# A change to a kernel

A Trainium2 kernel in raw Bass. Each change is traced through the code before it is run; then its result is given, and at the end why.

## The inputs

From the reference program:

~~~python
D_MODEL = 1024
BATCH = 1
SEQ = 1024
DEPTH = 2
DEC_BATCH = 8
DEC_SEQ = 16
PAST_LEN = 512
CHUNK = 64
Q_BLOCK = 128
HEAD_DIM = 64
N_HEADS = D_MODEL // 128
BR_W = N_HEADS * HEAD_DIM
H_A = N_HEADS
HD_A = HEAD_DIM
FORGET_BIAS = 3.0
H_B = N_HEADS
KV_B = max(1, N_HEADS // 4)
G_B = H_B // KV_B
HD_B = HEAD_DIM
WINDOW_B = 128
H_C = N_HEADS
NOPE_C = HEAD_DIM
ROPE_C = HEAD_DIM // 2
VHD_C = HEAD_DIM
Q_RANK = (3 * D_MODEL) // 8
KV_RANK = D_MODEL // 4
ROPE_THETA = 10000.0
LN_EPS = 1e-5
RMS_EPS = 1e-6
ALPHA = (2 * DEPTH) ** 0.25
BETA = (8 * DEPTH) ** -0.25
IN_SIZES = (BR_W, BR_W, BR_W, H_A, BR_W,
            H_B * HD_B, KV_B * HD_B, KV_B * HD_B, BR_W,
            Q_RANK, KV_RANK, ROPE_C, H_C * VHD_C,
            3 * D_MODEL)
IN_OFFSETS = tuple(int(o) for o in np.cumsum(IN_SIZES)[:-1])
N_IN = int(sum(IN_SIZES))
F32 = jnp.float32
kernel_name = 'hybrid_fox_swa_mla_streaming_step'
_drawn_inputs = setup_inputs
def setup_inputs(seed: int = 0) -> dict:
    key = jax.random.key(seed)
    ks = jax.random.split(key, 23)
    nrm = lambda k, shape, s: jax.random.normal(k, shape, F32) * s
    wb = min(WINDOW_B, PAST_LEN)
    return {
        'x_prompt': nrm(ks[0], (BATCH, SEQ, D_MODEL), 1.0),
        'x_sample': nrm(ks[1], (DEC_BATCH, DEC_SEQ, D_MODEL), 1.0),
        'cache_a_k': nrm(ks[2], (DEPTH, DEC_BATCH, PAST_LEN, H_A, HD_A), 1.0),
        'cache_a_v': nrm(ks[3], (DEPTH, DEC_BATCH, PAST_LEN, H_A, HD_A), 1.0),
        'cache_a_logf': jax.nn.log_sigmoid(FORGET_BIAS + nrm(ks[4], (DEPTH, DEC_BATCH, PAST_LEN, H_A), 1.0)),
        'cache_b_k': nrm(ks[5], (DEPTH, DEC_BATCH, wb, KV_B, HD_B), 1.0),
        'cache_b_v': nrm(ks[6], (DEPTH, DEC_BATCH, wb, KV_B, HD_B), 1.0),
        'cache_c_kv': nrm(ks[7], (DEPTH, DEC_BATCH, PAST_LEN, KV_RANK), 1.0),
        'cache_c_pe': nrm(ks[8], (DEPTH, DEC_BATCH, PAST_LEN, ROPE_C), 1.0),
        'ln_in_g': 1.0 + nrm(ks[9], (D_MODEL,), 0.02),
        'ln_in_b': nrm(ks[10], (D_MODEL,), 0.02),
        'w_in': nrm(ks[11], (DEPTH, D_MODEL, N_IN), D_MODEL ** -0.5),
        'b_f': FORGET_BIAS + nrm(ks[12], (DEPTH, H_A), 0.1),
        'w_uq': nrm(ks[13], (DEPTH, Q_RANK, H_C, NOPE_C + ROPE_C), Q_RANK ** -0.5),
        'w_uk': nrm(ks[14], (DEPTH, KV_RANK, H_C, NOPE_C), KV_RANK ** -0.5),
        'w_uv': nrm(ks[15], (DEPTH, KV_RANK, H_C, VHD_C), KV_RANK ** -0.5),
        'q_norm_g': 1.0 + nrm(ks[16], (DEPTH, Q_RANK), 0.02),
        'kv_norm_g': 1.0 + nrm(ks[17], (DEPTH, KV_RANK), 0.02),
        'sinks': nrm(ks[18], (DEPTH, H_B), 0.5),
        'w_br': nrm(ks[19], (DEPTH, 3, BR_W, D_MODEL), BETA * BR_W ** -0.5),
        'w_o': nrm(ks[20], (DEPTH, D_MODEL, D_MODEL), BETA * D_MODEL ** -0.5),
        'ln_g': 1.0 + nrm(ks[21], (DEPTH, D_MODEL), 0.02),
        'ln_b': nrm(ks[22], (DEPTH, D_MODEL), 0.02),
    }
def setup_inputs(seed=0):
    import zlib
    import numpy as np
    out = dict(_drawn_inputs(seed))
    spreads = {}
    factors = {'cache_a_k': 5.262,
     'cache_a_v': 4.029,
     'cache_a_logf': 8.0,
     'cache_c_kv': 8.0,
     'cache_c_pe': 8.0,
     'ln_in_g': 2.835,
     'ln_in_b': 2.719,
     'w_uq': 7.647,
     'w_uk': 8.0,
     'w_uv': 6.214,
     'q_norm_g': 8.0,
     'kv_norm_g': 2.956,
     'sinks': 29.176}
    for name, (base, spread) in spreads.items():
        noise = np.random.default_rng([zlib.crc32(name.encode()), seed]).standard_normal(out[name].shape)
        drawn = base * np.exp(spread * noise) if base else spread * noise
        out[name] = jnp.asarray(drawn.astype(out[name].dtype))
    for name, factor in factors.items():
        out[name] = (out[name] * factor).astype(out[name].dtype)
    return out
~~~

## The kernel

This version passes the check below. Parts that the changes do not touch are left out, as marked.

~~~python
from contextlib import ExitStack
import numpy as np
import concourse.bass as bass
from concourse import mybir
F32 = mybir.dt.float32
F32R = mybir.dt.float32r
BF16 = mybir.dt.bfloat16
ALU = mybir.AluOpType
ACT = mybir.ActivationFunctionType
AXX = mybir.AxisListType.X
ds = bass.ds
P = 128
D = 1024
DEPTH = 2
SEQ = 1024
NB, TS, PAST = 8, 16, 512
NT = SEQ // P + 1
PT = SEQ // P
TOK = NT * P
H, HD = 8, 64
# ... lines 21 to 23 left out
RP = 32
QR, KR = 384, 256
DC = HD + RP
# ... lines 27 to 30 left out
KT = D // P
# ... lines 32 to 63 left out
class Chain:
    def __init__(self, eng, sem, base=0):
        self.eng, self.sem, self.base, self.n = eng, sem, base, 0
    def link(self, ins):
        ins.then_inc(self.sem, 1)
        self.n += 1
        self.eng.wait_ge(self.sem, self.base + self.n)
class Phase:
    def __init__(self, nc, name):
        self.nc, self.name, self.ctx, self.sems = nc, name, ExitStack(), []
    def sb(self, name, shape, dt=F32):
        return self.ctx.enter_context(self.nc.sbuf_tensor(f"{self.name}_{name}", shape, dt))
    def ps(self, name, shape):
        return self.ctx.enter_context(self.nc.psum_tensor(f"{self.name}_{name}", shape, F32))
    def sem(self, name):
        s = self.nc.alloc_semaphore(f"{self.name}_{name}")
        self.sems.append(s)
        return s
# ... lines 82 to 87 left out
def rows(t):
    return slice(t * P, (t + 1) * P)
def load_constants(nc, C, T):
    ph = Phase(nc, "const")
    loaded = ph.sem("loaded")
    made = ph.sem("made")
    masks = ph.sb("masks", [P, 4 * P + TS])
    with nc.Block() as block:
        @block.sync
        def _(sp):
            for to, of in ((C["ident"][:], T["c_ident"]), (C["tri"][:], T["c_tri"]),
                           (masks[:, 0:P], T["c_mask_a"]), (masks[:, P:3 * P], T["c_mask_b"]),
                           (masks[:, 3 * P:4 * P], T["c_mask_c"]), (masks[:, 4 * P:], T["c_mask_o"])):
                sp.dma_start(to, of).then_inc(loaded, 16)
            sp.wait_ge(loaded, 16 * 6)
        @block.vector
        def _(dve):
# ... lines 105 to 107 left out
            dve.wait_ge(loaded, 16 * 6)
# ... lines 109 to 115 left out
def input_norm(nc, C, T):
    ph = Phase(nc, "norm")
    N = 4
    x = ph.sb("x", [P, N, D])
# ... lines 120 to 126 stand in the diff
    xs, ys = (T[n].rearrange("b t d -> (b t) d") for n in ("x_sample", "y_sample"))
    with nc.Block() as block:
        @block.sync
        def _(sp):
            for t in range(NT):
# ... lines 132 to 137 stand in the diff
                act.wait_ge(normed, t + 1)
                act.dma_start(xout[rows(t)] if t < PT else ys, x[:, t % N, :]).then_inc(x_stored[t % N], 16)
            act.dma_start(gb[:, 0, :], T["ln_in_g"].unsqueeze(0).to_broadcast([P, D])).then_inc(gb_loaded, 16)
            act.dma_start(gb[:, 1, :], T["ln_in_b"].unsqueeze(0).to_broadcast([P, D])).then_inc(gb_loaded, 16)
# ... lines 142 to 151 left out
        def _(dve):
            ch = Chain(dve, chain)
            dve.wait_ge(gb_loaded, 32)
            for t in range(NT):
                dve.wait_ge(x_loaded[t % N], 16 * (t // N + 1))
# ... lines 157 to 169 left out
CHUNKS = [
# ... lines 171 to 174 left out
    ("bv_ckv", [(O_BV, 128), (O_CKV, KR + RP), (O_AF, H)]),
]
NCH = len(CHUNKS)
WIDTH = [sum(w for _, w in parts) for _, parts in CHUNKS]
# ... lines 179 to 185 stand in the diff
    out = ph.sb("out", [P, 3, 512])
    sig = ph.sb("sig", [P, 3, 512])
    tmp = ph.sb("tmp", [P, 512])
    ss = ph.sb("ss", [P, 4])
    gq = ph.sb("gq", [P, QR])
    gkv = ph.sb("gkv", [P, KR])
    XA = EARLIEST
    xrow = C["early"]
    flat = C["early"][:].rearrange("p k n -> p (k n)")
    rope = flat[:, 0:NT * 128].rearrange("p (t c) -> p t c", t=NT)
    ropec = flat[:, NT * 128:NT * 192].rearrange("p (t c) -> p t c", t=NT)
    graw = [C["early"][:, half, :].rearrange("p (k n) -> p k n", k=KT // 2) for half in range(2)]
    gw_loaded, gw_hi, gw_lo = ph.sem("gw_loaded"), ph.sem("gw_hi"), ph.sem("gw_lo")
    x_loaded, x_taken = ph.ring("x_loaded", XA), ph.sem("x_taken")
    xt_made, xh_made, xl_made = ph.sem("xt_made"), ph.sem("xh_made"), ph.sem("xl_made")
    tabs = ph.sem("tabs")
    raw_loaded = ph.ring("raw_loaded", 4)
    wh_made, w_ready = ph.sem("wh_made"), ph.ring("w_ready", 2)
# ... lines 204 to 207 left out
    chain, achain = ph.sem("chain"), ph.sem("achain")
    w_src = T["w_in"].rearrange("l (kt p) n -> l p kt n", p=P)
    def stores_before(c, j):
        if c > NCH - 2:
            return 3 * (NCH - 2) + 2 * 3 * (c - (NCH - 2))
        return 3 * c
# ... lines 214 to 227 stand in the diff
                sp.wait_ge(w_ready[(c - 1) % 2], KT * ((c - 1) // 2) + 2 * q + 2)
                load(sp, c, q)
            for q in range(4):
                load_ahead(1, q)
            for c in range(NCH):
                if c in (1, 2):
                    half = c - 1
                    sp.dma_start(graw[half], w_src[l, :, 4 * half:4 * half + 4, O_GATE:O_GATE + GW]).then_inc(gw_loaded, 16)
# ... lines 236 to 239 left out
                for t in range(NT):
                    sp.wait_ge(out_ready[c % 2], NT * (c // 2) + t + 1)
                    for a, b, to in STORES[CHUNKS[c][0]]:
                        sp.dma_start(to(T, S, l, t), out[:, t % 3, a:b]).then_inc(out_stored[t % 3], 16)
                    if t % 2 == 1 and c + 2 < NCH:
# ... lines 245 to 260 stand in the diff
            pool.wait_ge(x_taken, 2 * NT)
            for half in range(2):
                hi, lo = (C["gw0"][:, r, 4 * half:4 * half + 4] for r in range(2))
                pool.wait_ge(gw_loaded, 16 * (half + 1))
                nc.gpsimd.tensor_copy(hi, graw[half]).then_inc(gw_hi, 1)
                pool.wait_ge(gw_hi, half + 1)
                nc.gpsimd.tensor_tensor(lo, graw[half], hi.bitcast(F32), ALU.subtract).then_inc(gw_lo, 1)
            pool.wait_ge(gw_lo, 2)
# ... lines 269 to 275 stand in the diff
                        pe.wait_ge(xl_made, n - 3)
                    for j in range(4):
                        kt = 4 * g + j
# ... lines 279 to 289 stand in the diff
                    mm = nc.tensor.matmul(bank, lo, wh[:, u, kt, 0:w], start=False, stop=kt == KT - 1)
                mm.then_inc(acc_ready, 1)
            def chunk(k, u, w=512):
# ... lines 293 to 304 stand in the diff
                chunk(i, 1)
                chunk(i + 1, 0)
            chunk(NCH // 2 - 1, 1)
            chunk(NCH // 2, 0, WIDTH[-1])
        @block.scalar
        def _(act):
            def x_high(t):
                for g in range(2):
                    n = 2 * t + g
                    act.wait_ge(x_taken, n + 1)
# ... lines 315 to 328 stand in the diff
                for t in range(NT):
                    j = t % 3
                    bank = acc[:, 4 * u + t % 4, :]
                    n_st = stores_before(c, j) + (t // 3) * (len(STORES[kind]))
# ... lines 333 to 335 left out
                    if kind in ("aq", "ak", "av"):
                        nc.scalar.activation(out[:, j, :], bank, ACT.Copy,
# ... lines 338 to 349 left out
                    if c == 0 and t + XA < NT:
                        x_high(t + XA)
                    if t < KT and c + 1 < NCH:
                        split_hi(act, c + 1, 1 - u, t, WIDTH[c + 1])
        @block.vector
        def _(dve):
            ch = Chain(dve, chain)
            def x_low(t):
                for g in range(2):
                    n = 2 * t + g
                    dve.wait_ge(xh_made, n + 1)
# ... lines 361 to 370 stand in the diff
                for t in range(NT):
                    j = t % 3
                    bank = acc[:, 4 * u + t % 4, :]
                    n_st = stores_before(c, j) + (t // 3) * (len(STORES[kind]))
# ... lines 375 to 404 left out
                    if c == 0 and t + XA < NT:
                        x_low(t + XA)
                    if t < KT and c + 1 < NCH:
# ... lines 408 to 411 left out
def rotate(nc, ch, tmp, out, x, table):
    _, heads, width = x.shape
# ... lines 414 to 422 left out
def _tile_of(prompt, sample, merge_p, merge_s):
    def at(T, S, l, t):
# ... lines 425 to 444 left out
def latent_keys(nc, C, T, S, l):
    ph = Phase(nc, "lat")
# ... lines 447 to 471 left out
    wq_loaded, wkv_loaded, rope_loaded, chain = (ph.sem(n) for n in ("wq_loaded", "wkv_loaded", "rope_loaded", "chain"))
# ... lines 473 to 482 left out
        ph.sem(n) for n in ("q_taken", "q_out", "k_taken", "k_out", "v_out"))
    stored, first_loaded = ph.ring("stored", 2), ph.sem("first_loaded")
    HQ = H // 2
    ckv, cpe = T["p_c_kv"].rearrange("l b s r -> l (b s) r"), T["p_c_pe"].rearrange("l b s r -> l (b s) r")
    with nc.Block() as block:
        @block.sync
        def _(sp):
            def load(t):
# ... lines 491 to 494 left out
                sp.dma_start(ql[:, u, :], S["ql"][rows(t)]).then_inc(rows_loaded[u], 16)
# ... lines 496 to 499 left out
            sp.dma_start(bf[:], T["b_f"][ds(l, 1), :].to_broadcast([P, H])).then_inc(bf_loaded, 16)
# ... lines 501 to 504 left out
            for i in range(RING):
                src = first_rows[i % 2].rearrange("(t p) c -> p t c", p=P)
                sp.dma_start(C["row"][:, i, :, 0:HD], src[:, :, i // 2 * HD:i // 2 * HD + HD]).then_inc(first_loaded, 16)
            for t in range(EARLY_FILLS):
                sp.wait_ge(g_taken, t + 1)
                sp.dma_start(S["gates"][rows(t), 0:GW], gout[:, t, :]).then_inc(g_stored, 16)
            win = ("l b s h d -> l b s (h d)")
            for name, of in (("k", S["kb"]), ("v", S["vb"])):
                sp.dma_start(T[f"p_b_{name}"].rearrange(win)[l, 0], of[(PT - 1) * P:PT * P]).then_inc(f_stored, 16)
                sp.dma_start(T[f"s_b_{name}"].rearrange(win)[l, :, 0:P - TS],
                             T[f"cache_b_{name}"].rearrange(win)[l, :, TS:P]).then_inc(f_stored, 16)
                sp.dma_start(T[f"s_b_{name}"].rearrange(win)[l, :, P - TS:P],
                             of[PT * P:TOK].rearrange("(b t) c -> b t c", b=NB)).then_inc(f_stored, 16)
# ... lines 518 to 520 left out
            for t in range(NT):
# ... lines 522 to 524 left out
                sp.dma_start(S["qc"][rows(t)], qo[:, u].rearrange("p h d -> p (h d)")).then_inc(stored[u], 16)
                if t < PT:
                    sp.wait_ge(k_taken, t + 1)
                    sp.wait_ge(v_out, t + 1)
                    sp.dma_start(S["kc"][rows(t)], ko[:, u].rearrange("p h d -> p (h d)")).then_inc(stored[u], 16)
                    sp.dma_start(S["vc"][rows(t)], vo[:, u, :]).then_inc(stored[u], 16)
# ... lines 531 to 536 left out
            sp.wait_ge(first_loaded, 16 * RING)
        @block.tensor
        def _(pe):
            def turn(t):
                u = t % RS
                pe.wait_ge(rows_loaded[u], 48 * (t // RS + 1) if t < PT else 48 * (t // RS) + 16)
                if t >= 1:
                    pe.wait_ge(ql_made, t)
                    pe.wait_ge(kl_made, t)
                if t == 3:
                    pe.wait_ge(sums_kept, 1)
                for k in range(QR // P):
                    mm = nc.tensor.transpose(tq[:, k * P:(k + 1) * P], ql[:, u, k * P:(k + 1) * P], C["ident"][:])
                if t < PT:
                    for k in range(KR // P):
                        mm = nc.tensor.transpose(tk[:, k * P:(k + 1) * P], kl[:, u, k * P:(k + 1) * P], C["ident"][:])
                mm.then_inc(t_made, 1)
# ... lines 554 to 567 left out
            for t in range(EARLY_FILLS):
                for k in range(KT):
                    hi, lo = (x[:, k, rows(t)] for x in (C["xh"], C["xl"]))
                    wh, wl = (C["gw0"][:, r, k, :] for r in range(2))
# ... lines 572 to 607 left out
        def _(act):
# ... lines 609 to 611 left out
            def take_turned(t):
                act.wait_ge(t_made, t + 1)
                nc.scalar.activation(qth[:, t % 2], tq[:, 0:QR].rearrange("p (k n) -> p k n", n=P), ACT.Copy).then_inc(qh_made, 1)
# ... lines 615 to 623 left out
            for raw, hi, lo in splits[:KQ]:
                nc.scalar.activation(hi, raw, ACT.Copy).then_inc(w_hi, 1)
# ... lines 626 to 628 left out
            for raw, hi, lo in splits[KQ:]:
                nc.scalar.activation(hi, raw, ACT.Copy).then_inc(w_hi, 1)
# ... lines 631 to 634 left out
            for t in range(NT):
# ... lines 636 to 639 left out
                nc.scalar.activation(qo[:, u, :, 0:HD].rearrange("p (g h) d -> p g h d", g=2),
                                     aq[:, 2 * u:2 * u + 2, 0:HQ * DC].rearrange("p g (h d) -> p g h d", h=HQ)[:, :, :, 0:HD],
                                     ACT.Copy, scale=SCALE_C).then_inc(q_taken, 1)
                if t + 1 < NT:
                    take_turned(t + 1)
                if t < PT:
                    act.wait_ge(kv_made, t + 1)
                    nc.scalar.activation(ko[:, u, :, 0:HD], heads_of(ak[:], H), ACT.Copy).then_inc(k_taken, 1)
        @block.vector
        def _(dve):
# ... lines 650 to 663 left out
            for i, (raw, hi, lo) in enumerate(splits):
# ... lines 665 to 667 left out
                nc.vector.tensor_tensor(lo, raw, hi.bitcast(F32), ALU.subtract).then_inc(w_lo, 1)
# ... lines 669 to 697 left out
RING = 4
# ... lines 699 to 736 left out
def prompt_attention(nc, C, T, S, l):
    ph = Phase(nc, "att")
    order = attention_order()
    EM = DC
    qt, kt = ph.sb("qt", [EM, 2, 2, SEQ]), ph.sb("kt", [EM, 2, 2, SEQ])
    row = C["row"]
# ... lines 743 to 751 left out
    row_loaded, early_loaded = ph.ring("row_loaded", RING), ph.sem("early_loaded")
    vs_loaded, sink_loaded = ph.ring("vs_loaded", 2), ph.sem("sink_loaded")
    ones_ready, extra_ready, chain = ph.sem("ones_ready"), ph.sem("extra_ready"), ph.sem("chain")
# ... lines 755 to 777 left out
    def bank_free(eng, g):
        if g >= 2:
            eng.wait_ge(tr_taken[g % 2], g // 2)
    def copied(eng, g):
        eng.wait_ge(tr_taken[g % 2], g // 2 + 1)
# ... lines 783 to 786 left out
    def row_ready(eng, n, x, u):
        i = load_of[n, x, u]
        if i >= RING:
            eng.wait_ge(row_loaded[i % RING], 16 * (i // RING))
    with nc.Block() as block:
        @block.sync
        def _(sp):
            def load_row(i):
# ... lines 795 to 797 left out
                sp.wait_ge(tr_made, prep_of(*loads[i - RING], 1) + 1)
                src = S["q" + kind][0:SEQ] if x == "q" else {
# ... lines 800 to 802 left out
                sp.dma_start(row[:, i % RING, :, 0:w], src.rearrange("(t p) c -> p t c", p=P)[:, :, h * w:(h + 1) * w])\
                    .then_inc(row_loaded[i % RING], 16)
            def load_vs(n):
# ... lines 806 to 809 left out
                if kind == "b":
                    src = S["vb"][0:SEQ].rearrange("(t p) c -> p t c", p=P)[:, :, pair // 2 * HD:pair // 2 * HD + HD]
                    sp.dma_start(v[:, n % 2, :, 0:HD], src).then_inc(vs_loaded[n % 2], 16)
                else:
                    src = (T["p_a_v"].rearrange("l b (t p) h d -> l p (b t) (h d)", p=P)[l] if kind == "a" else
# ... lines 815 to 829 left out
            sp.dma_start(C["early"][:], w_br_tiles(T, l)[:, 0:EARLIEST, :]).then_inc(early_loaded, 16)
# ... lines 831 to 856 left out
        def _(pool):
# ... lines 858 to 870 left out
        def _(pe):
# ... lines 872 to 904 left out
            def turn(n, m):
                kind = UNITS[n][0]
                pe.wait_ge(exp_ready, sub(n, m) + 1)
                for g, js in zip(groups["turn", n, m], copied_groups(kind, m // 2)):
                    bank_free(pe, g)
                    for j in js:
                        mm = nc.tensor.transpose(tr[:, g % 2, (j % 4) * P:(j % 4 + 1) * P], p[:, m % 2, j * P:(j + 1) * P],
                                                 C["ident"][:])
                    mm.then_inc(tr_made, 1)
# ... lines 914 to 935 left out
            def fill(n, t):
# ... lines 937 to 940 left out
                wh, wl = gate_weights(n)
# ... lines 942 to 956 left out
        def _(act):
# ... lines 958 to 968 left out
            def turn(n, m):
                if len(groups["turn", n, m]) == 2:
                    g = groups["turn", n, m][0]
                    act.wait_ge(tr_made, g + 1)
                    nc.scalar.activation(pt[:, m % 2, 0:512], tr[:, g % 2, :], ACT.Copy).then_inc(tr_taken[g % 2], 1)
# ... lines 974 to 989 left out
        def _(dve):
# ... lines 991 to 1010 left out
            def turn(n, m):
                kind, a = UNITS[n][0], m // 2
                g, js = groups["turn", n, m][-1], copied_groups(kind, a)[-1]
                dve.wait_ge(tr_made, g + 1)
                nc.vector.tensor_copy(pt[:, m % 2, js[0] * P:(js[-1] + 1) * P], tr[:, g % 2, 0:len(js) * P])\
                    .then_inc(tr_taken[g % 2], 1)
                if m % 2:
                    i, both = PT * n + a, slice((m - 1) % 4, m % 4 + 1)
                    if a == 0:
                        dve.wait_ge(vs_loaded[n % 2], 32 * (n // 2 + 1))
                    if i >= 1:
                        dve.wait_ge(tr_made, groups["gate", (i - 1) // PT, (i - 1) % PT][0] + 1)
                    dve.wait_ge(exp_ready, sub(n, m) + 1)
                    ch.link(nc.vector.reciprocal(stat[:, both, 2:3], stat[:, both, 1:2]))
                    nc.vector.tensor_tensor(heads_of(sgr[:], 2), heads_of(sg[:, n % 2, a, :], 2),
                                            stat[:, both, 2:3].to_broadcast([P, 2, HD]), ALU.mult).then_inc(sgr_ready, 1)
# ... lines 1027 to 1048 left out
def stream_attention(nc, C, T, S, l):
    ph = Phase(nc, "str")
    U, UC, KB, NK = 2, 3, PAST // P, PAST
# ... lines 1052 to 1081 left out
        ph.sem(n) for n in ("const_f", "const_c", "sel_loaded", "gate_ab", "gate_c", "sink_loaded"))
# ... lines 1083 to 1085 left out
        ph.sem(n) for n in ("zeroed", "lf_ready", "sel_ready", "lfo_ready", "sink_set"))
# ... lines 1087 to 1093 left out
    chain, end_made, res_ready, stored, early_loaded = (
        ph.sem(n) for n in ("chain", "end_made", "res_ready", "stored", "early_loaded"))
# ... lines 1096 to 1106 left out
    with nc.Block() as block:
        @block.sync
        def _(sp):
# ... lines 1110 to 1138 left out
            sp.dma_start(qpc[:], q3[:, :, HD:DC]).then_inc(rows_c, 16)
# ... lines 1140 to 1154 left out
            sp.dma_start(C["early2"][:], w_br_tiles(T, l)[:, EARLIEST:EARLY, :]).then_inc(early_loaded, 16)
# ... lines 1156 to 1169 left out
        def _(pool):
# ... lines 1171 to 1180 left out
        def _(pe):
            def turn(bank, tile, n):
                for j in range(n):
                    mm = nc.tensor.transpose(bank[:, j * P:(j + 1) * P], tile[:, j * P:(j + 1) * P], ident)
                return mm
            pe.wait_ge(rows_a, 32)
            turn(ssa[:, 0:512], qoa, 4).then_inc(pre_made, 1)
            turn(ssa[:, 512:1024], koa, 4).then_inc(pre_made, 1)
            pe.wait_ge(rows_c, 64)
            turn(ssc[:, 0:512], qoc, 4).then_inc(pre_made, 1)
# ... lines 1191 to 1221 left out
            turn(ssb, qob, 4).then_inc(pre_made, 1)
# ... lines 1223 to 1266 left out
            def turn_own(p, at, made):
                nc.tensor.transpose(tr1[0:TS, 0:P], p[:, at:at + TS], ident).then_inc(made, 1)
# ... lines 1269 to 1350 left out
        def _(act):
            def const(sem, to, of):
                act.dma_start(to, of).then_inc(sem, 16)
# ... lines 1354 to 1372 left out
            nc.scalar.activation(qtc[:].rearrange("p g n -> p (g n)"), ssc[:, 0:512], ACT.Copy).then_inc(act_pre, 1)
# ... lines 1374 to 1377 left out
            nc.scalar.activation(*heads_pe(tr0, 0), ACT.Copy).then_inc(act_pre, 1)
            act.wait_ge(pre_made, 7)
            nc.scalar.activation(fsplit[:, 0:NK], ssa[:, 0:NK], ACT.Copy, scale=-1.0).then_inc(act_pre, 1)
            act.wait_ge(pre_made, 8)
            nc.scalar.activation(fsplit[:, NK:], ssa[:, NK:NK + P], ACT.Copy, scale=-1.0).then_inc(act_pre, 1)
# ... lines 1383 to 1386 left out
            nc.scalar.activation(*absorbed(0, 0, ssc[:, 0:512]), ACT.Copy).then_inc(act_pre, 1)
            act.wait_ge(pre_made, 10)
            nc.scalar.activation(*absorbed(1, 0, tr0[:]), ACT.Copy).then_inc(act_pre, 1)
            act.wait_ge(pre_made, 12)
            nc.scalar.activation(ktob[:], oo[:, 0:P], ACT.Copy).then_inc(act_pre, 1)
# ... lines 1392 to 1402 left out
            def take(n, to):
                act.wait_ge(tr0_made, n)
                nc.scalar.activation(to, tr0[:], ACT.Copy).then_inc(tr0_taken, 1)
# ... lines 1406 to 1417 left out
        def _(dve):
# ... lines 1419 to 1506 left out
            out_c(NB - 1)
            dve.wait_ge(gate_c, 16)
            dve.wait_ge(end_made, 1)
# ... lines 1510 to 1515 stand in the diff
    return T["w_br"].rearrange("l n (k p) d -> l p (n k) d", p=P)[l]
def w_o_tiles(T, l):
    return T["w_o"].rearrange("l (k p) d -> l p k d", p=P)[l]
def up_projection(nc, C, T, S, l):
    ph = Phase(nc, "up")
    KB = 3 * BR // P
    wh = ph.sb("wh", [P, KB, D], F32R)
    wl = ph.sb("wl", [P, KB, D], F32R)
    raw = ph.sb("raw", [P, 3, D])
# ... lines 1525 to 1527 left out
    gates = ph.sb("gates", [P, 2, 3, D])
    mix = ph.sb("mix", [P, 2, D])
# ... lines 1530 to 1532 left out
    raw_loaded = ph.ring("raw_loaded", 3)
    early_loaded = ph.sem("early_loaded")
    wh_made, wl_made = ph.sem("wh_made"), ph.sem("wl_made")
    brt_loaded, gates_loaded = ph.ring("brt_loaded", 2), ph.ring("gates_loaded", 2)
    tr_made, bh_made, bl_made = ph.sem("tr_made"), ph.sem("bh_made"), ph.sem("bl_made")
    up_made, up_taken, chain = ph.sem("up_made"), ph.sem("up_taken"), ph.sem("chain")
    stored = ph.ring("stored", 2)
    w_src = w_br_tiles(T, l)
    AHEAD = ((0, 1), (2,))
    def raw_tile(k):
        return early_tile(C, k) if k < EARLY else raw[:, (k - EARLY) % 3, :]
    def channels(tile, t, g):
        return tile[:, t % 2, 4 * g:4 * g + 4, :].rearrange("p k n -> p (k n)")
    with nc.Block() as block:
        @block.sync
        def _(sp):
# ... lines 1549 to 1564 left out
            for k in range(EARLY, KB):
                if k >= EARLY + 3:
                    sp.wait_ge(wl_made, k - 2)
                sp.dma_start(raw_tile(k), w_src[:, k, :]).then_inc(raw_loaded[(k - EARLY) % 3], 16)
                if k == EARLY + 2:
                    load_gates(0)
            for t in range(1, NT):
                load_channels(t)
                load_gates(t)
                if t == 1:
                    sp.dma_start(C["early"][:], w_o_tiles(T, l)[:, 0:EARLIEST, :]).then_inc(early_loaded, 16)
                    sp.dma_start(C["early2"][:], w_o_tiles(T, l)[:, EARLIEST:EARLY, :]).then_inc(early_loaded, 16)
            sp.wait_ge(early_loaded, 32)
        @block.tensor
        def _(pe):
            def turn(branches):
                pe.wait_ge(brt_loaded[PT % 2], 16 * (PT // 2) + 48)
                for g in branches:
                    if g == 2:
                        pe.wait_ge(bl_made, 3 * PT + 1)
                    for j in range(4):
                        mm = nc.tensor.transpose(tr[:, g % 2, j * P:(j + 1) * P], brt[:, PT % 2, 4 * g + j, :],
                                                 C["ident"][:])
                    mm.then_inc(tr_made, 1)
            for t in range(NT):
                u = t % 2
                pe.wait_ge(bl_made, 3 * (t + 1))
                for n in range(3):
                    for half in range(2):
# ... lines 1594 to 1596 left out
                        if t == 0 and half == 0:
                            pe.wait_ge(wl_made, 4 * (n + 1))
# ... lines 1599 to 1608 left out
        def _(act):
# ... lines 1610 to 1620 left out
            for k in range(KB):
                if k >= EARLY:
                    act.wait_ge(raw_loaded[(k - EARLY) % 3], 16 * ((k - EARLY) // 3 + 1))
                nc.scalar.activation(wh[:, k, :], raw_tile(k), ACT.Copy).then_inc(wh_made, 1)
            for t in range(NT):
# ... lines 1626 to 1628 left out
                act.dma_start(S["mix"][rows(t)], mix[:, t % 2, :]).then_inc(stored[t % 2], 16)
# ... lines 1630 to 1632 left out
        def _(dve):
# ... lines 1634 to 1640 left out
            for k in range(KB):
                dve.wait_ge(wh_made, k + 1)
                nc.vector.tensor_tensor(wl[:, k, :], raw_tile(k), wh[:, k, :].bitcast(F32), ALU.subtract)\
                    .then_inc(wl_made, 1)
# ... lines 1645 to 1666 left out
def output_projection(nc, C, T, S, l):
    ph = Phase(nc, "out")
    wh = ph.sb("wh", [P, KT, D], F32R)
    wl = ph.sb("wl", [P, KT, D], F32R)
    raw = ph.sb("raw", [P, KT - EARLY, D])
    mix = ph.sb("mix", [P, 2, D])
    mh = ph.sb("mh", [P, 2, KT, P], F32R)
    ml = ph.sb("ml", [P, 2, KT, P], F32R)
    x = ph.sb("x", [P, 3, D])
    gb = ph.sb("gb", [P, 2, D])
    st = ph.sb("st", [P, 2, 6])
    mv = ph.sb("mv", [P, 2, 4])
    tr = ph.ps("tr", [P, 2, 512])
    acc = ph.ps("acc", [P, 4, 512])
    gb_loaded, raw_loaded = ph.sem("gb_loaded"), ph.sem("raw_loaded")
    wh_made, wl_made = ph.sem("wh_made"), ph.sem("wl_made")
# ... lines 1683 to 1689 stand in the diff
        return early_tile(C, k) if k < EARLY else raw[:, k - EARLY, :]
    def x_rows(t):
        return T["y_prompt"][0][rows(t)] if t < PT else T["y_sample"].rearrange("b t d -> (b t) d")
    with nc.Block() as block:
        @block.sync
        def _(sp):
            def load_mix(t):
                if t >= 2:
                    sp.wait_ge(tr_made, 2 * (t - 1))
                sp.dma_start(mix[:, t % 2, :], S["mix"][rows(t)]).then_inc(mix_loaded[t % 2], 16)
            def load_x(t):
                if t >= 3:
                    sp.wait_ge(x_stored[t % 3], 16 * (t // 3))
                sp.dma_start(x[:, t % 3, :], x_rows(t)).then_inc(x_loaded[t % 3], 16)
            load_mix(0)
            for k in range(EARLY, KT):
                sp.dma_start(raw_tile(k), w_src[:, k, :]).then_inc(raw_loaded, 16)
            load_mix(1)
            load_x(0)
            sp.dma_start(gb[:, 0, :], T["ln_g"][ds(l, 1), :].to_broadcast([P, D])).then_inc(gb_loaded, 16)
            sp.dma_start(gb[:, 1, :], T["ln_b"][ds(l, 1), :].to_broadcast([P, D])).then_inc(gb_loaded, 16)
            for t in range(1, NT):
# ... lines 1712 to 1717 stand in the diff
                u = t % 2
                pe.wait_ge(mix_loaded[u], 16 * (t // 2 + 1))
                for g in range(2):
                    n = 2 * t + g
                    if n >= 2:
                        pe.wait_ge(ml_made, n - 1)
                    for j in range(4):
                        k = 4 * g + j
                        mm = nc.tensor.transpose(tr[:, n % 2, j * P:(j + 1) * P], mix[:, u, k * P:(k + 1) * P],
                                                 C["ident"][:])
                    mm.then_inc(tr_made, 1)
            turn(0)
            for t in range(NT):
                u = t % 2
                pe.wait_ge(ml_made, 2 * (t + 1))
                for half in range(2):
                    a = 2 * u + half
                    if half == 1 and t + 1 < NT:
                        turn(t + 1)
                    if t >= 2:
                        pe.wait_ge(y_taken, 2 * (t - 2) + half + 1)
                    cols = slice(512 * half, 512 * half + 512)
                    for k in range(KT):
                        if t == 0 and half == 0:
                            pe.wait_ge(wl_made, k + 1)
                        nc.tensor.matmul(acc[:, a, :], mh[:, u, k, :], wh[:, k, cols], start=k == 0, stop=False)
                        nc.tensor.matmul(acc[:, a, :], mh[:, u, k, :], wl[:, k, cols], start=False, stop=False)
                        mm = nc.tensor.matmul(acc[:, a, :], ml[:, u, k, :], wh[:, k, cols], start=False, stop=k == KT - 1)
                    mm.then_inc(y_made, 1)
        @block.scalar
        def _(act):
            def turned(t):
                for g in range(2):
                    n = 2 * t + g
                    act.wait_ge(tr_made, n + 1)
                    nc.scalar.activation(mh[:, t % 2, 4 * g:4 * g + 4, :].rearrange("p k n -> p (k n)"), tr[:, n % 2, :],
                                         ACT.Copy, scale=0.5).then_inc(mh_made, 1)
# ... lines 1755 to 1758 left out
            for k in range(KT):
                if k == EARLY:
                    act.wait_ge(raw_loaded, 16 * (KT - EARLY))
                nc.scalar.activation(wh[:, k, :], raw_tile(k), ACT.Copy).then_inc(wh_made, 1)
# ... lines 1763 to 1774 left out
        def _(dve):
# ... lines 1776 to 1785 left out
            for k in range(KT):
                dve.wait_ge(wh_made, k + 1)
                nc.vector.tensor_tensor(wl[:, k, :], raw_tile(k), wh[:, k, :].bitcast(F32), ALU.subtract)\
                    .then_inc(wl_made, 1)
            dve.wait_ge(gb_loaded, 32)
            for t in range(NT):
                u = t % 2
                xt = x[:, t % 3, :]
                dve.wait_ge(x_loaded[t % 3], 16 * (t // 3 + 1))
                for half in range(2):
                    if half == 1 and t + 1 < NT:
                        turned(t + 1)
                    dve.wait_ge(y_made, 2 * t + half + 1)
                    cols = slice(512 * half, 512 * half + 512)
                    nc.vector.scalar_tensor_tensor(out=xt[:, cols], in0=xt[:, cols], scalar=ALPHA,
                                                   in1=acc[:, 2 * u + half, :], op0=ALU.mult, op1=ALU.add)\
                        .then_inc(y_taken, 1)
                dve.wait_ge(y_taken, 2 * (t + 1))
                norm_rows(nc, dve, ch, xt, gb, st, mv[:, u, :], var_ready, std_ready, t, normed)
    ph.end()
_INS = ["x_prompt", "x_sample", "cache_a_k", "cache_a_v", "cache_a_logf", "cache_b_k", "cache_b_v",
        "cache_c_kv", "cache_c_pe", "ln_in_g", "ln_in_b", "w_in", "b_f", "w_uq", "w_uk", "w_uv",
        "q_norm_g", "kv_norm_g", "sinks", "w_br", "w_o", "ln_g", "ln_b"]
_OUTS = [("y_prompt", (1, SEQ, D)), ("y_sample", (NB, TS, D)),
         ("p_a_k", (DEPTH, 1, SEQ, H, HD)), ("p_a_v", (DEPTH, 1, SEQ, H, HD)), ("p_a_logf", (DEPTH, 1, SEQ, H)),
         ("p_b_k", (DEPTH, 1, P, KVB, HD)), ("p_b_v", (DEPTH, 1, P, KVB, HD)),
         ("p_c_kv", (DEPTH, 1, SEQ, KR)), ("p_c_pe", (DEPTH, 1, SEQ, RP)),
         ("s_a_k", (DEPTH, NB, TS, H, HD)), ("s_a_v", (DEPTH, NB, TS, H, HD)), ("s_a_logf", (DEPTH, NB, TS, H)),
         ("s_b_k", (DEPTH, NB, P, KVB, HD)), ("s_b_v", (DEPTH, NB, P, KVB, HD)),
         ("s_c_kv", (DEPTH, NB, TS, KR)), ("s_c_pe", (DEPTH, NB, TS, RP))]
_SCRATCH = [("gates", 3 * D), ("qa", BR), ("qb", BR), ("sg0", BR), ("sg1", BR), ("sg2", BR), ("ql", QR),
            ("kb", KVB * HD), ("vb", KVB * HD), ("qc", H * DC), ("kc", H * DC), ("vc", BR),
            ("br0", BR), ("br1", BR), ("br2", BR), ("mix", D)]
def build(nc, T):
    S = {name: nc.dram_tensor(f"scratch_{name}", (TOK, w), F32, kind="Internal").ap() for name, w in _SCRATCH}
    S["brt"] = nc.dram_tensor("scratch_brt", (3 * BR, SEQ), F32, kind="Internal").ap()
    with ExitStack() as ctx:
        def keep(name, shape, dt=F32):
            return ctx.enter_context(nc.sbuf_tensor(f"keep_{name}", shape, dt))
        C = {"ident": keep("ident", [P, P]), "tri": keep("tri", [P, P]), "ident16": keep("ident16", [P, P], BF16),
             "mask_a": keep("mask_a", [P, P], BF16), "mask_b": keep("mask_b", [P, 2 * P], BF16),
             "mask_c": keep("mask_c", [P, P], BF16),
# ... lines 1828 to 1850 stand in the diff
    nc = _bacc.Bacc("TRN2", target_bir_lowering=False, num_devices=1)
    arrays, T = {}, {}
    given = {name: inputs[name] for name in _INS}
    given.update(host_constants())
# ... lines 1855 to 1865 left out
        T[name] = nc.dram_tensor(f"in_{name}", a.shape, mybir.dt.from_np(a.dtype), kind="ExternalInput").ap()
    for name, shape in _OUTS:
        T[name] = nc.dram_tensor(f"out_{name}", shape, F32, kind="ExternalOutput").ap()
    build(nc, T)
    r = _run(nc, [arrays], core_ids=[0])
    return tuple(r.results[0][f"out_{name}"] for name, _ in _OUTS)
~~~

## The check

Each version is built for the chip and then run in the instruction-level simulator with its race detector on. The run must end, and the outputs must be finite and agree with the reference within bounds. A version can fail by a data race, a semaphore race, a deadlock, NaN or inf, wrong values, a read of memory that it has not written, or a refusal by the build. The simulator fills memory that was never written with NaN and refuses most reads of bytes that still belong to an earlier tile.

## Change 1, to the kernel above

~~~diff
--- before.py
+++ after.py
@@ -120,7 +120,7 @@
     gb = ph.sb("gb", [P, 2, D])
     st = ph.sb("st", [P, 2, 6])
     mv = ph.sb("mv", [P, 2, 4])
-    gb_loaded, chain = ph.sem("gb_loaded"), ph.sem("chain")
+    gb_loaded, chain, first_loaded = ph.sem("gb_loaded"), ph.sem("chain"), ph.sem("first_loaded")
     x_loaded, x_stored = ph.ring("x_loaded", N), ph.ring("x_stored", N)
     var_ready, std_ready, normed = ph.sem("var_ready"), ph.sem("std_ready"), ph.sem("normed")
     xin, xout = T["x_prompt"][0], T["y_prompt"][0]
@@ -132,6 +132,10 @@
                 if t >= N:
                     sp.wait_ge(x_stored[t % N], 16 * (t // N))
                 sp.dma_start(x[:, t % N, :], xin[rows(t)] if t < PT else xs).then_inc(x_loaded[t % N], 16)
+            load_first_weights(sp, C, T, 0, first_loaded)
+            for t in range(EARLIEST):
+                load_first_rows(sp, C, T, t, first_loaded)
+            sp.wait_ge(first_loaded, 16 * (1 + EARLIEST))
         @block.scalar
         def _(act):
             def store(t):
@@ -179,7 +183,8 @@
 def projections(nc, C, T, S, l):
     ph = Phase(nc, "proj")
     xh, xl = C["xh"], C["xl"]
-    raw = ph.sb("raw", [P, 4, 2, 512])
+    raw_last = ph.sb("raw_last", [P, 2, 512])
+    raw = [C["early2"][:, q, :].rearrange("p (h n) -> p h n", h=2) for q in range(FIRST_Q)] + [raw_last]
     wh = ph.sb("wh", [P, 2, KT, 512], F32R)
     wl = ph.sb("wl", [P, 2, KT, 512], F32R)
     acc = ph.ps("acc", [P, 8, 512])
@@ -214,14 +219,13 @@
     def load(eng, c, q):
         at = 0
         for col, w in CHUNKS[c][1]:
-            eng.dma_start(raw[:, q, :, at:at + w], w_src[l, :, 2 * q:2 * q + 2, ds(col, w)]).then_inc(raw_loaded[q], 16)
+            eng.dma_start(raw[q][:, :, at:at + w], w_src[l, :, 2 * q:2 * q + 2, ds(col, w)]).then_inc(raw_loaded[q], 16)
             at += w
     with nc.Block() as block:
         @block.sync
         def _(sp):
-            for t in range(NT):
-                if t >= XA:
-                    sp.wait_ge(x_taken, 2 * (t - XA + 1))
+            for t in range(XA, NT):
+                sp.wait_ge(x_taken, 2 * (t - XA + 1))
                 src = T["y_prompt"][0][rows(t)] if t < PT else T["y_sample"].rearrange("b t d -> (b t) d")
                 sp.dma_start(xrow[:, t % XA, :], src).then_inc(x_loaded[t % XA], 16)
             def load_ahead(c, q):
@@ -245,16 +249,18 @@
                         load_ahead(c + 2, t // 2)
             for j in range(3):
                 sp.wait_ge(out_stored[j], 16 * (stores_before(NCH - 1, j) + 3 * len(STORES[CHUNKS[-1][0]])))
-        def raw_loads(c):
+        def raw_loads(c, q):
+            came = int(q < FIRST_Q)
             if c >= NCH - 2:
-                return (NCH - 2) + sum(len(parts) for _, parts in CHUNKS[NCH - 2:c + 1])
-            return c + 1
+                return (NCH - 2) + sum(len(parts) for _, parts in CHUNKS[NCH - 2:c + 1]) - came
+            return c + 1 - came
         def split_hi(act, c, u, kt, w=512):
-            act.wait_ge(raw_loaded[kt // 2], 16 * raw_loads(c))
-            nc.scalar.activation(wh[:, u, kt, 0:w], raw[:, kt // 2, kt % 2, 0:w], ACT.Copy).then_inc(wh_made, 1)
+            if raw_loads(c, kt // 2):
+                act.wait_ge(raw_loaded[kt // 2], 16 * raw_loads(c, kt // 2))
+            nc.scalar.activation(wh[:, u, kt, 0:w], raw[kt // 2][:, kt % 2, 0:w], ACT.Copy).then_inc(wh_made, 1)
         def split_lo(dve, c, u, kt, w=512):
             dve.wait_ge(wh_made, KT * c + kt + 1)
-            nc.vector.tensor_tensor(wl[:, u, kt, 0:w], raw[:, kt // 2, kt % 2, 0:w],
+            nc.vector.tensor_tensor(wl[:, u, kt, 0:w], raw[kt // 2][:, kt % 2, 0:w],
                                     wh[:, u, kt, 0:w].bitcast(F32), ALU.subtract).then_inc(w_ready[u], 1)
         @block.gpsimd
         def _(pool):
@@ -269,7 +275,8 @@
         @block.tensor
         def _(pe):
             def turn(t):
-                pe.wait_ge(x_loaded[t % XA], 16 * (t // XA + 1))
+                if t >= XA:
+                    pe.wait_ge(x_loaded[t % XA], 16 * (t // XA))
                 for g in range(2):
                     n = 2 * t + g
                     if n >= 4:
@@ -279,11 +286,13 @@
                         mm = nc.tensor.transpose(acc[:, 4 + n % 4, j * P:(j + 1) * P],
                                                  xrow[:, t % XA, kt * P:(kt + 1) * P], C["ident"][:])
                     mm.then_inc(x_taken, 1)
-            def tile(k, u, w, t):
+            def tile(k, u, w, t, by_weights=False):
                 if t >= 4:
                     pe.wait_ge(out_ready[u], NT * k + t - 3)
                 bank = acc[:, 4 * u + t % 4, 0:w]
                 for kt in range(KT):
+                    if by_weights:
+                        pe.wait_ge(w_ready[0], kt + 1)
                     hi, lo = (m[:, kt, t * P:(t + 1) * P] for m in (xh, xl))
                     nc.tensor.matmul(bank, hi, wh[:, u, kt, 0:w], start=kt == 0, stop=False)
                     nc.tensor.matmul(bank, hi, wl[:, u, kt, 0:w], start=False, stop=False)
@@ -293,12 +302,14 @@
                 pe.wait_ge(w_ready[u], KT * (k + 1))
                 for t in range(NT):
                     tile(k, u, w, t)
-            for t in range(XA):
+            for t in range(2):
                 turn(t)
-            pe.wait_ge(w_ready[0], KT)
+            pe.wait_ge(xl_made, 2)
             for t in range(NT):
                 pe.wait_ge(xl_made, 2 * (t + 1))
-                tile(0, 0, 512, t)
+                tile(0, 0, 512, t, by_weights=t == 0)
+                if t == 0:
+                    turn(2)
                 if t + XA < NT:
                     turn(t + XA)
             with pe.Fori(0, NCH // 2 - 1) as i:
@@ -315,14 +326,15 @@
                     nc.scalar.activation(xh[:, 4 * g:4 * g + 4, t * P:(t + 1) * P],
                                          acc[:, 4 + n % 4, :].rearrange("p (j n) -> p j n", j=4),
                                          ACT.Copy).then_inc(xh_made, 1)
-            for q in range(4):
+            for q in range(FIRST_Q, 4):
                 load(act, 0, q)
             act.dma_start(gq[:], T["q_norm_g"][ds(l, 1), :].to_broadcast([P, QR])).then_inc(tabs, 16)
             act.dma_start(gkv[:], T["kv_norm_g"][ds(l, 1), :].to_broadcast([P, KR])).then_inc(tabs, 16)
-            for t in range(XA):
-                x_high(t)
+            x_high(0)
             for kt in range(KT):
                 split_hi(act, 0, 0, kt)
+            for t in range(1, XA):
+                x_high(t)
             n_ss = 0
             for c in range(NCH):
                 kind, u = CHUNKS[c][0], c % 2
@@ -361,10 +373,11 @@
                     dst = (slice(None), slice(4 * g, 4 * g + 4), slice(t * P, (t + 1) * P))
                     nc.vector.tensor_tensor(xl[dst], acc[:, 4 + n % 4, :].rearrange("p (j n) -> p j n", j=4),
                                             xh[dst].bitcast(F32), ALU.subtract).then_inc(xl_made, 1)
-            for t in range(XA):
-                x_low(t)
+            x_low(0)
             for kt in range(KT):
                 split_lo(dve, 0, 0, kt)
+            for t in range(1, XA):
+                x_low(t)
             n_sig = n_ss = 0
             for c in range(NCH):
                 kind, u = CHUNKS[c][0], c % 2
@@ -1510,6 +1523,12 @@
             nc.vector.tensor_tensor(res[:], ssa[:, 0:BR], sgc[:], ALU.mult).then_inc(res_ready, 1)
     ph.end()
 EARLIEST, EARLY = 3, 6
+FIRST_Q = 3
+def load_first_rows(eng, C, T, t, loaded):
+    eng.dma_start(C["early"][:, t, :], T["y_prompt"][0][rows(t)]).then_inc(loaded, 16)
+def load_first_weights(eng, C, T, l, loaded):
+    src = T["w_in"].rearrange("l (kt p) n -> l p kt n", p=P)[l, :, 0:2 * FIRST_Q, ds(CHUNKS[0][1][0][0], 512)]
+    eng.dma_start(C["early2"][:].rearrange("p k (h n) -> p (k h) n", h=2), src).then_inc(loaded, 16)
 def early_tile(C, k):
     return C["early"][:, k, :] if k < EARLIEST else C["early2"][:, k - EARLIEST, :]
 def w_br_tiles(T, l):
@@ -1683,7 +1702,7 @@
     mix_loaded = ph.ring("mix_loaded", 2)
     x_loaded, x_stored = ph.ring("x_loaded", 3), ph.ring("x_stored", 3)
     tr_made, mh_made, ml_made = ph.sem("tr_made"), ph.sem("mh_made"), ph.sem("ml_made")
-    y_made, y_taken, chain = ph.sem("y_made"), ph.sem("y_taken"), ph.sem("chain")
+    y_made, y_taken, chain, first_loaded = (ph.sem(n) for n in ("y_made", "y_taken", "chain", "first_loaded"))
     var_ready, std_ready, normed = ph.sem("var_ready"), ph.sem("std_ready"), ph.sem("normed")
     w_src = w_o_tiles(T, l)
     def raw_tile(k):
@@ -1712,6 +1731,12 @@
                 if t + 1 < NT:
                     load_mix(t + 1)
                 load_x(t)
+                if t == EARLIEST + 2:
+                    sp.wait_ge(wl_made, EARLY)
+                    load_first_weights(sp, C, T, DEPTH - 1, first_loaded)
+                    for of in range(EARLIEST):
+                        load_first_rows(sp, C, T, of, first_loaded)
+            sp.wait_ge(first_loaded, 16 * (1 + EARLIEST))
         @block.tensor
         def _(pe):
             def turn(t):
@@ -1828,23 +1853,21 @@
              "mask_o": keep("mask_o", [P, TS], BF16),
              "ones": keep("ones", [P, P]), "eps": keep("eps", [P, 2]),
              "forget": keep("forget", [P, NT, H]), "fsum": keep("fsum", [P, PT, H])}
+        C["early"] = keep("early", [P, EARLIEST, D])
+        C["early2"] = keep("early2", [P, EARLY - EARLIEST, D])
         load_constants(nc, C, T)
         input_norm(nc, C, T)
-        C["early"] = keep("early", [P, EARLIEST, D])
+        C["row"] = C["early2"][:].rearrange("p k n -> p (k n)").rearrange("p (r t c) -> p r t c", r=RING, t=PT)
         with nc.Fori(0, DEPTH) as l:
             with nc.sbuf_tensor("keep_xh", [P, KT, TOK], F32R) as xh, nc.sbuf_tensor("keep_xl", [P, KT, TOK], F32R) as xl, \
                     nc.sbuf_tensor("keep_gw0", [P, 2, KT, GW], F32R) as gw0:
                 C["xh"], C["xl"], C["gw0"] = xh, xl, gw0
                 projections(nc, C, T, S, l)
-                with nc.sbuf_tensor("keep_row", [P, RING, PT, DC], F32) as row:
-                    C["row"] = row
-                    latent_keys(nc, C, T, S, l)
-                    prompt_attention(nc, C, T, S, l)
-            with nc.sbuf_tensor("early2", [P, EARLY - EARLIEST, D], F32) as early2:
-                C["early2"] = early2
-                stream_attention(nc, C, T, S, l)
-                up_projection(nc, C, T, S, l)
-                output_projection(nc, C, T, S, l)
+                latent_keys(nc, C, T, S, l)
+                prompt_attention(nc, C, T, S, l)
+            stream_attention(nc, C, T, S, l)
+            up_projection(nc, C, T, S, l)
+            output_projection(nc, C, T, S, l)
 def kernel(**inputs):
     import concourse.bacc as _bacc
     from concourse.bass_utils import run_bass_kernel_spmd as _run
~~~

### Trace

1. Hunks in order.
 - input_norm: new semaphore `first_loaded`. After its loads, the sync queue issues one DMA of layer 0 weights into `early2` and three DMAs of rows into `early`, then waits for 64.
 - projections: `raw[0..2]` become views of `early2` and `raw[3]` is `raw_last`. `load` indexes the list. x loads start at t=3.
 - `raw_loads` takes q, and `split_hi`/`split_lo` index the list.
 - PE: `turn` skips its wait for t<3, `tile` may wait per weight, and the start order changes (turn 0, turn 1, tile 0, turn 2).
 - ACT and DVE: x tile 0, then the eight splits, then x tiles 1 and 2.
 - Helpers and `FIRST_Q = 3`.
 - output_projection: the same preload at t == 5, for layer `DEPTH - 1`.
 - build: `early` and `early2` are kept from the start, and `row` becomes a view of `early2`.

2. Space. `raw` was 4\*2\*512\*4 = 16384 bytes per partition. Now `raw_last` (4096) plus `early2` (3\*1024\*4 = 12288) gives 16384. In latent_keys and prompt_attention `row` was 4\*8\*96\*4 = 12288, now replaced by the same 12288. In the last three phases `early2` was already live. The constant and norm phases gain 24 KiB beside a 16 KiB `x` and an 8 KiB `gb`, which is small in the 208 KiB that the Trainium skill's page "SBUF — State Buffer" leaves usable. No growth in the tight phases.

3. Does input_norm read `y_prompt` rows before they land? The stores go out on the ACT queue, and queue order would give nothing; the Trainium skill's page "DMA: Bandwidth & Descriptors" says only a full completion count orders two DMAs. The sync queue runs `sp.wait_ge(x_stored[t % N], 16 * (t // N))`. With N=4, t=4 waits for x_stored[0] at 16 (tile 0), t=5 for x_stored[1] at 16 (tile 1), t=6 for x_stored[2] at 16 (tile 2). The second increment on each of those rings belongs to tile t+4, whose load follows that very wait, so 16 can only mean the first tile. The three row loads come after all of these. Later stores touch other rows. Closed.

4. `first_loaded`: 1 + 3 DMAs of 16 make 64, and `16 * (1 + EARLIEST)` is 64, waited for only as the full total. The Block and the phase end before projections reads the data, and the sync engine cannot leave the Block sooner.

5. Layout of the first weights. The destination `"p k (h n) -> p (k h) n"` has k step 1024 and h step 512, so the merged dim has step 512 and count 6. The source is kt 0:6 with 512 columns. `raw[q]` half h is merged index 2q+h, which equals kt = 2q+h as `raw[kt // 2][:, kt % 2, 0:w]` reads it. Is chunk 0 one part of 512 columns? The CHUNKS head is left out, but the old `raw_loads` returning c+1 and the default `w=512` for chunk 0 agree with that. All three views keep the partition in dim 0. `CHUNKS` and `FIRST_Q` are module names resolved at call time.

6. Counts on `raw_loaded`. For q<3, `raw_loads(0, q)` = 0, so no wait, and the data came in the earlier phase. For c=1 it is 1: the first DMA on raw_loaded[q] is `load_ahead(1, q)`, so 16 matches. For q=3, c=0 gives 1, from `for q in range(FIRST_Q, 4): load(act, 0, q)`. The last two chunks subtract one for q<3 also. Overwriting raw[q] with chunk 1 waits for w_ready[0] at 2q+2, after DVE's second read of that quarter; ACT's reads precede through `wh_made`. Closed.

7. Counts on `x_loaded`. t=3 uses slot 0, and PE waits 16\*(3//3) = 16, its first load. t=6 waits 32, and t=8 (slot 2) waits 32. The load of t=3 waits x_taken 2, so row 0 has been transposed. Matching.

8. Deadlock at the start? PE does turn 0 and turn 1 (n=0..3, no bank wait), then waits xl_made 2. ACT does x_high(0) on x_taken 1, 2; DVE does x_low(0). Then ACT's eight split_hi need only raw, with q=3 from ACT's own earlier DMA, and DVE follows on wh_made 1..8. PE tile 0 waits `w_ready[0]` at 1..8, all reachable. Next turn(2): n=4, 5 wait xl_made 1, 2, held. ACT's x_high(2) waits x_taken 6, supplied by turn(2), which needs nothing later from ACT. turn(3): n=6, 7 wait xl_made 3, 4, from x_low(1) in the prologue; its row load needed only x_taken 2.

9. Does the circle through sync close? Sync must pass t=8, x_taken 12, before `load_ahead(1, 0)`. x_taken 12 comes from turn(5), after tile 2 and on xl_made 8. That is x_low(3) at DVE's t=0, fed by x_high(3) at ACT's t=0; both stand ahead of `split_hi`/`split_lo` for chunk 1 in the printed loops. turn(3) follows tile 0, which needs no out slot. Output slots are fresh for t<3. Tile 2 needs xl_made 6, prologue work. No cycle. Middle trip t=4: tile waits out_ready[0] at 1, as before. Last trip t=8 waits xl_made 18, so banks 4..7 are drained before chunk 1.

10. PSUM banks. The turns use 4+n%4, chunk 0 uses 0..3. turn(2) re-enters banks 4 and 5 after xl_made 1, 2, by which time both readers of n=0, 1 are done. Tile 0 in bank 0 runs beside ACT and DVE reading 6 and 7. The removed wait `w_ready[0], KT` is covered for later tiles by kt=7's wait for 8, and wl/wh for chunk 0 are rewritten only for chunk 2.

11. `early` within projections: graw loads begin at c=1, after sync has seen out_ready[0] at 9, which needs every x tile. The rope loads are in left-out lines, untouched by the diff.

12. `row` as a view: [P, 3072] into 4\*8\*96 = 3072, exact. Its first writes are the latent_keys loads; early2's last projections readers are in the ended phase. Stream attention then loads `early2` after prompt_attention ends. Reads of `row` wait on `row_loaded` or the previous phase's `first_loaded`, as printed. Slices on a view serve as on a tensor, as `rope` already does.

13. output_projection at t == 5. load_x(3), (4), (5) waited x_stored[0], [1], [2] at 16, so rows 0..2 of the new `y_prompt` are stored; the store itself is in left-out lines, but the same wait guards overwriting x. `wl_made` at 6 means DVE has read k=0..5, and each followed wh_made, so ACT too has finished with `early` and `early2`. The w_o DMAs into both were waited for (32) in up_projection. Layer index 1 is right for the trip l=0; on trip l=1 the load is unused but legal. Sync drains 64 before the phase ends. The next writer of these buffers is projections, after its reads.

14. Weighing. The riskiest access is the DRAM read-back of rows 0..2 into `early`, closed by the per-slot x_stored waits in steps 3 and 13; the start-order cycle of step 9 is the second, closed by x_high(3)/x_low(3) standing before the chunk 1 splits. No fault stands, so the forecast is that the version passes.

Verdict before the run: it passes the check (chance of passing: 90 in 100).

### Result

The version passed the check. It also gave the right result on a Trainium2 chip.

## Why change 1 passed

A near version failed with a data race:

~~~text
PsumBankConflict: PSUM bank conflict (core 0): Activation READ(proj_acc) and the earlier PE WRITE(proj_acc) both use PSUM bank 4, partitions 0-31, and nothing orders them: the earlier instruction is PE instruction #52 and engine Activation is only synchronized with PE instructions through #44.
Prior Instruction I-993 :  PE Matmult out=[dt.float32@proj_acc_set+2432:[[4096, 128], [1, 128]]] in=[dt.float32@keep_ident_set:[[128, 128], [1, 128]], dt.float32@keep_early_set+2432:[[3072, 128], [1, 128]]] start_tensor_calc=True stop_tensor_calc=True is_transpose=True tile_size=(128, 128) tile_position=(0, 0)  update:S[proj_x_taken]++1
[cut]
~~~

From that version to this one:

~~~diff
--- before.py
+++ after.py
@@ -307,8 +307,8 @@
             pe.wait_ge(xl_made, 2)
             for t in range(NT):
-                if t == 1:
-                    turn(2)
                 pe.wait_ge(xl_made, 2 * (t + 1))
                 tile(0, 0, 512, t, by_weights=t == 0)
+                if t == 0:
+                    turn(2)
                 if t + XA < NT:
                     turn(t + XA)
~~~

The easiest break is the new start order on PE. `x_taken` only counts: ACT's `x_high(t)` waits for `n + 1` with `n = 2 * t + g` and then reads bank 4 + n % 4, so the transposes must be issued in the order 0, 1, 2, 3. That rule comes from the code. Here `if t == 0: turn(2)` follows tile 0 and precedes `turn(t + XA)`, so counts 5 and 6 belong to `turn(2)`.

The near version issued `turn(2)` at t == 1, after `turn(3)`. Count 5 then came from the first half of `turn(3)`, which writes bank 6, while `x_high(2)` read bank 4. The message fits exactly. The earlier write reads `keep_early` at 2432 = 2 * 1024 + 384, which is slot 2, and writes `proj_acc` at 2432 = 4 * 512 + 384, bank 4: the last transpose of the first half of `turn(2)`. Counting from one, 16 transposes, 24 matmuls of tile 0 and 4 transposes make #44, the end of the first half of `turn(3)`; 8 more make #52.

The Trainium skill's PSUM page says that such a TensorE write and ScalarE read in one bank and quadrant raise a hardware error when they happen at the same time; no run of the near version on a chip is shown.

The trace in hindsight. The forecast was right. Step 8 came nearest to the deciding fact: it has `turn(2)` supply `x_taken` 6, but it checks that the waits can be met, not that the count would belong to another tile if the turns were swapped; step 14 ranks the DRAM read-back highest instead. The numbers recount: `x_taken` 12 at t=8, xl_made 7 and 8 for `turn(5)`, 64 for `first_loaded`. Step 5 inferred chunk 0's single part, whose own line is left out, from other printed lines; step 11 leaned on left-out rope loads, step 12 on left-out reads of `row`, and step 13 on a left-out store. The pass supports those, and the result on the chip was right too.

To carry over. When a start-up sequence is reordered around a counting semaphore, check that the producer still issues its items in the order in which the consumer numbers them, as well as that every wait can be met.
